# A change to a kernel

A Trainium2 kernel in Tile. Each change is traced through the code before it is run; then its result is given, and at the end why.

## The inputs

From the reference program:

~~~python
D_MODEL = 1024
BATCH = 1
SEQ = 128
DEPTH = 2
DEC_BATCH = 1
DEC_SEQ = 512
PAST_LEN = 128
GRID_W = 64
N_EVEN = (DEPTH + 1) // 2
N_ODD = DEPTH // 2
D_FF = 2816
N_MOD = 9
A_HEADS = 4
A_DK = 128
A_DV = 128
A_W = A_HEADS * A_DK
B_HEADS = 4
B_DK = 64
B_DV = 128
B_QK = B_HEADS * B_DK
B_V = B_HEADS * B_DV
GATE_RANK = 16
GLA_TAU = 16.0
CHUNK = 64
AB_SPLIT = (A_W, A_W, A_W, A_W, A_W, B_QK, B_QK, B_V, B_V, GATE_RANK, GATE_RANK)
AB_IN = sum(AB_SPLIT)
AB_OUT = A_W + B_V
C_HEADS = 16
C_KV_HEADS = 4
C_GROUPS = C_HEADS // C_KV_HEADS
C_HEAD_DIM = 64
C_Q = C_HEADS * C_HEAD_DIM
C_KV = C_KV_HEADS * C_HEAD_DIM
C_SPLIT = (C_Q, C_KV, C_KV)
C_IN = C_Q + 2 * C_KV
WINDOW = 128
BLOCK = 128
ROPE_AXIS_DIM = C_HEAD_DIM // 2
ROPE_FREQS = ROPE_AXIS_DIM // 2
ROPE_BASE = 10000.0
ALPHA = (2.0 * DEPTH) ** 0.25
BETA = (8.0 * DEPTH) ** -0.25
LN_EPS = 1e-5
RMS_EPS = 1e-6
NEG_BIG = -1e30
kernel_name = "hybrid_hgrn2_gla_swa_prefix_dit_step"
~~~

The reference program's inputs, by name, type and shape:

~~~text
x_prompt: float32 [1, 128, 1024]
x_sample: float32 [1, 512, 1024]
state_hgrn: float32 [1, 1, 2, 4, 128, 128]
state_gla: float32 [1, 1, 2, 4, 64, 128]
cache_k: float32 [1, 1, 128, 4, 64]
cache_v: float32 [1, 1, 128, 4, 64]
c: float32 [1, 1024]
c_ctx: float32 [1024]
w_mod: float32 [2, 1024, 9216]
b_mod: float32 [2, 9216]
ln_g: float32 [2, 3, 1024]
ln_b: float32 [2, 3, 1024]
ffn_w1: float32 [2, 2, 1024, 2816]
ffn_w3: float32 [2, 2, 1024, 2816]
ffn_w2: float32 [2, 2, 2816, 1024]
w_in_ab: float32 [1, 1024, 4128]
hgrn_lb: float32 [2, 2, 512]
gla_gate_up: float32 [1, 2, 16, 256]
gla_gate_b: float32 [1, 2, 256]
norm_a: float32 [1, 128]
norm_b: float32 [1, 128]
w_out_ab: float32 [1, 1024, 1024]
w_qkv_c: float32 [1, 1024, 1536]
sink_c: float32 [1, 16]
w_out_c: float32 [1, 1024, 1024]
~~~

## The kernel

This version passes the check below. Parts that the changes do not touch are left out, as marked.

~~~python
import math
from contextlib import ExitStack, nullcontext
import numpy as np
import concourse.bass as bass
import concourse.tile as tile
from concourse import mybir
from concourse._compat import with_exitstack
F32 = mybir.dt.float32
F32R = mybir.dt.float32r
BF16 = mybir.dt.bfloat16
U8 = mybir.dt.uint8
AF = mybir.ActivationFunctionType
ALU = mybir.AluOpType
AX = mybir.AxisListType
P = 128
D = 1024
KT = D // P
NTT = 5
NTOK = NTT * P
FF = 2816
FT = FF // P
ALPHA = 4.0 ** 0.25
LN_EPS = 1e-5
RMS_EPS = 1e-6
DOWN = {1: (0, 1), 3: (2,), 4: (3, 4), 6: (5, 6), 8: (7, 8), 10: (9, 10)}
DOWN_DIRECT = {4: (0, 1, 2, 3), 9: (4, 5, 6, 7, 8), 10: (9, 10)}
PLAIN = 2
HALF = NTOK // 2
NCH = NTOK // 64
@with_exitstack
def tile_backbone(ctx, tc, A):
    nc = tc.nc
    PS = bass.MemoryType.PSUM
    const = ctx.enter_context(tc.tile_pool(name="const", bufs=1))
    xp = ctx.enter_context(tc.tile_pool(name="xp", bufs=1))
    hp = ctx.enter_context(tc.tile_pool(name="hp", bufs=1))
    gp = ctx.enter_context(tc.tile_pool(name="gp", bufs=1))
    lnp = ctx.enter_context(tc.tile_pool(name="lnp", bufs=2))
    rawp = ctx.enter_context(tc.tile_pool(name="rawp", bufs=2))
    wp = ctx.enter_context(tc.tile_pool(name="wp", bufs=4))
    sm = ctx.enter_context(tc.tile_pool(name="sm", bufs=4))
    pst = ctx.enter_context(tc.tile_pool(name="pst", bufs=2, space=PS))
    def cload(name, shape, src, dt=F32):
        t = const.tile(shape, dt, name=name)
        nc.gpsimd.dma_start(t, src)
        return t
    self32 = lnp.tile([4, 2, P], F32, tag="hf", name="self32")
    nc.sync.dma_start(self32, A["sel"])
    ident = cload("ident", [P, P], A["ident"])
    x = [xp.tile([P, D], F32, name=f"x{t}") for t in range(NTT)]
    sel = const.tile([4, 2, P], F32R, name="sel")
    nc.scalar.copy(sel, self32)
    mhalf = const.tile([P, 8], F32, name="mhalf")
# ... lines 54 to 56 left out
    modc = [const.tile([P, 2, 72], F32, name=f"modc{l}") for l in range(2)]
    state = {}
    def after_pow(on=True):
        return tc.issue_after(state["pow"]) if on and "pow" in state else nullcontext()
    def pow_mhalf(dst, src, n):
        state["pow"] = nc.gpsimd.tensor_tensor(dst, src, mhalf[:, 0:n], op=ALU.pow).ins
    def split(raw, dst):
        nc.scalar.copy(dst[:, 0], raw)
        nc.vector.tensor_tensor(dst[:, 1], raw, dst[:, 0].bitcast(F32), op=ALU.subtract)
    def wunit(src, pool=None):
        raw = rawp.tile([P, D], F32, tag="raw", name="raw")
        nc.sync.dma_start(raw, src)
        w = (pool or wp).tile([P, 2, D], F32R, tag="w", name="w")
        split(raw, w)
        return w
    def mm3(out, lhi, llo, rhi, rlo, start, stop, **kw):
        nc.tensor.matmul(out, lhi, rhi, start=start, stop=False, **kw)
        nc.tensor.matmul(out, lhi, rlo, start=False, stop=False, **kw)
        nc.tensor.matmul(out, llo, rhi, start=False, stop=stop, **kw)
    hcur = {}
    def new_h():
        hcur["h"] = hp.tile([P, 2, KT, NTOK], F32R, tag="h", name="h")
    def mod_dot(l, ch, raw, cb, mp, vs=(0, 1)):
        for v in vs:
            j = mp.tile([P, D], BF16, tag="junk", name="junk")
            nc.vector.scalar_tensor_tensor(j, raw, 1.0, cb[v], op0=ALU.mult, op1=ALU.mult,
                                           accum_out=modc[l][:, v, ch:ch + 1])
    def mod_chunk(l, ch, cb, mp):
        raw = lnp.tile([P, D], F32, tag="hf", name="mraw")
        with after_pow():
            nc.sync.dma_start(raw, A["wmod"][l, ch])
        mod_dot(l, ch, raw, cb, mp)
    def mod_part_done(l, part):
        sl = slice(part * 8, part * 8 + 8)
        for v in range(2):
            nc.vector.tensor_tensor(modc[l][:, v, sl], modc[l][:, v, sl], bmod[:, l, sl], op=ALU.add)
    def gate_tile(l, part, half, pool=None):
        g = gp.tile([P, 2, D], F32, tag="gate", name="gate")
        gs = sm.tile([P, 8, 2, 2], F32R, tag="gs", name="gs", bufs=1)
# ... lines 96 to 99 left out
        for q in range(2):
            if pool is None:
                row = lnp.tile([4, 512], F32R, tag="hf", name="grow")
            else:
                row = pool.tile([4, 512], F32R, tag="junk", name="grow")
            pt = pst.tile([4, 512], F32, tag="t", name="gpt")
# ... lines 106 to 109 left out
            for v in range(2):
                ps = pst.tile([P, 512], F32, tag="t", name="gps")
# ... lines 112 to 114 left out
    abc = [const.tile([P, 2, 2, KT], F32, name=f"abc{i}") for i in range(2)]
    def affine_cols(i, l, part_shift, part_scale, ln):
        ab = abc[i]
        for v in range(2):
            s = modc[l][:, v, part_scale * 8:part_scale * 8 + 8]
            sh = modc[l][:, v, part_shift * 8:part_shift * 8 + 8]
            gcol, bcol = lncol[:, 0, ln], lncol[:, 1, ln]
            nc.vector.scalar_tensor_tensor(ab[:, v, 0], s, 1.0, gcol, op0=ALU.add, op1=ALU.mult)
            nc.vector.scalar_tensor_tensor(ab[:, v, 1], s, 1.0, bcol, op0=ALU.add, op1=ALU.mult)
            nc.vector.tensor_tensor(ab[:, v, 1], ab[:, v, 1], sh, op=ALU.add)
        return ab
    def to_hidden(t, src, ab, quarters=(0, 1)):
        v = 1 if t == 4 else 0
        h = hcur["h"]
        sl = slice(t * P, (t + 1) * P)
        hf = lnp.tile([P, KT, P], F32, tag="hf", name="hf")
        for q in quarters:
            ps = pst.tile([P, 4, P], F32, tag="t", name="trps")
# ... lines 133 to 146 left out
    def ln_rows(ln, pool, tag, bufs):
        rows = []
        for i in range(2):
            t = pool.tile([P, D], F32, tag=tag, name="lnbc", bufs=bufs)
            nc.gpsimd.dma_start(t, A["lnrow"][ln, i].unsqueeze(0).to_broadcast([P, D]))
            rows.append(t)
        return rows
    stats = {}
    def half_stats(t, dh):
        if t not in stats:
            stats[t] = sm.tile([P, 2, 6], F32, tag=f"bst{t}", name=f"bst{t}", bufs=1)
        nc.vector.bn_stats(stats[t][:, dh], x[t][:, dh * 512:(dh + 1) * 512])
    def layer_norm(t, ab, rows=None, out=None, hidden=True):
        xt = x[t]
        mv = sm.tile([P, 2], F32, tag="mv", name="mv")
        ve = sm.tile([P, 1], F32, tag="ve", name="ve")
# ... lines 163 to 165 left out
        else:
            nm = sm.tile([P, 1], F32, tag="nmr", name="nmr")
            j = rows[2].tile([P, D], BF16, tag="junk", name="junk")
# ... lines 169 to 171 left out
            j = rows[2].tile([P, D], BF16, tag="junk", name="junk")
            nc.scalar.activation(j, xt, AF.Square, bias=nm, accum_out=mv[:, 1:2])
            nc.vector.tensor_scalar(ve, mv[:, 1:2], 1.0 / D, LN_EPS, op0=ALU.mult, op1=ALU.add)
        rs = sm.tile([P, 1], F32, tag="rs", name="rs")
        pow_mhalf(rs, ve, 1)
        if out is None:
            nm = sm.tile([P, 1], F32, tag="nmr", name="nmr")
# ... lines 179 to 197 left out
    def ln_affine(ln):
        rows = {}
        def one(i, t):
            if i not in rows:
                rows[i] = lnp.tile([P, D], F32, tag="hf", name="lnbc")
                nc.sync.dma_start(rows[i], A["lnrow"][ln, i].unsqueeze(0).to_broadcast([P, D]))
            for h in range(2):
                sl = slice(h * 512, h * 512 + 512)
                nc.vector.tensor_tensor(x[t][:, sl], x[t][:, sl], rows[i][:, sl], op=(ALU.mult, ALU.add)[i])
        return [lambda i=i, t=t: one(i, t) for i in range(2) for t in range(NTT)]
    def fold(t, dh, ps, gate, first, last, eng=None):
        sl = slice(dh * 512, dh * 512 + 512)
        v = 1 if t == 4 else 0
        tmp = sm.tile([P, 512], F32, tag="ftmp", name="ftmp", bufs=2)
        state["dve"] = nc.vector.tensor_tensor(tmp, ps, gate[:, v, sl], op=ALU.mult).ins
        if first:
            nc.vector.scalar_tensor_tensor(x[t][:, sl], x[t][:, sl], ALPHA, tmp, op0=ALU.mult, op1=ALU.add)
        else:
            (eng or nc.vector).tensor_tensor(x[t][:, sl], x[t][:, sl], tmp, op=ALU.add)
        if last:
            half_stats(t, dh)
    def start(cp, gq, psu, raws, product):
        early = {(0, 4): 0, (1, 1): 1, (1, 2): 2}
        crow = lnp.tile([4, D], F32, tag="hf", name="crow")
        nc.sync.dma_start(crow, A["crow"])
        cc = sm.tile([P, KT, 2], F32, tag="cc", name="cc", bufs=1)
        nc.scalar.dma_start(cc, A["ccol"])
        flat = [wp.tile([P, 2, D], F32R, tag="w", name="wst").rearrange("p a b -> p (a b)") for _ in range(4)]
        flat += [gq.tile([P, 2 * 2 * NTOK], F32R, tag="g", name="gst")[:, :2 * D] for _ in range(4)]
# ... lines 227 to 241 left out
        for v in range(2):
            t = cp.tile([P, D], F32, tag="cb", name="cb", bufs=2)
            for q in range(2):
                ps = psu.tile([P, 512], F32, tag="u", name="cbps")
# ... lines 246 to 251 left out
        for q in range(2):
            ps = psu.tile([P, 512], F32, tag="u", name="mps")
# ... lines 254 to 259 left out
            row = lnp.tile([2, 512], F32, tag="hf", name="mrow")
            nc.scalar.copy(row, ps[0:2])
            pt = pst.tile([P, 4, 2], F32, tag="t", name="mpt")
# ... lines 263 to 276 left out
    lbr = const.tile([P, 2, 2, 4], F32, name="lbr")
    nc.gpsimd.dma_start(lbr, A["hgrn_lb"])
    lb = const.tile([P, 2, 2, 4], F32, name="lb")
    mx = sm.tile([P, 2, 4], F32, tag="lbm", name="lbm")
# ... lines 281 to 288 left out
    def ffn_direct(li, gate_spec, fillers, nxt, ln):
        with ExitStack() as c2:
            rawp2 = c2.enter_context(tc.tile_pool(name="rawp2", bufs=2))
            gq = c2.enter_context(tc.tile_pool(name="gq", bufs=6))
            et = c2.enter_context(tc.tile_pool(name="et", bufs=2))
            cp = c2.enter_context(tc.tile_pool(name="cp", bufs=1))
            psu = c2.enter_context(tc.tile_pool(name="psu", bufs=6, space=PS))
            cb = []
            for v in range(2 if li > 0 else 0):
                t = cp.tile([P, D], F32, tag="cb", name="cb", bufs=2)
# ... lines 299 to 304 left out
            def rawtile(src):
                count["raw"] += 1
                t = (rawp if count["raw"] % 4 in (1, 2) else rawp2).tile([P, D], F32, tag="raw", name="raw")
                nc.sync.dma_start(t, src)
                return t
            def first_raws(j):
                for i in range(2):
                    first[i, j] = rawtile(A["w13"][li, 0, i, j])
            def wsplit(raw, home=None):
                if home is None:
                    w = wp.tile([P, 2, D], F32R, tag="w", name="w")
                else:
                    w = home.tile([P, 2, 2, NTOK], F32R, tag="g", name="gw").rearrange("p a b c -> p (a b c)")
                    w = w[:, :2 * D].rearrange("p (a b) -> p a b", a=2)
                split(raw, w)
                return w
            NP = FT // 2
# ... lines 322 to 325 left out
            def step(n):
                at["n"] += n
                with tc.issue_after(state["dve"]):
                    while todo and (ntodo - len(todo)) * (3 * NP - 4 - late) < ntodo * at["n"]:
                        todo.pop(0)(cb, cp)
            def up(p, gt):
                ws, banks = {}, {}
                h = hcur["h"]
                def unit(i, j):
                    if (i, j) not in ws:
                        ws[i, j] = wsplit(first[i, j] if (p, li) == (0, 0) else rawtile(A["w13"][li, p, i, j]))
                    return ws[i, j]
                def part(g, i, j):
                    w = unit(i, j)
                    for m in range(2):
                        if j == 0:
                            banks[g, i, m] = psu.tile([P, 512], F32, tag="u", name="aps")
                        for k in range(4):
                            o = m * 512 + k * P
                            r = h[:, :, 4 * j + k, g * HALF:(g + 1) * HALF]
                            mm3(banks[g, i, m][:, :HALF], w[:, 0, o:o + P], w[:, 1, o:o + P], r[:, 0], r[:, 1],
                                j + k == 0, j == 1 and k == 3)
# ... lines 348 to 366 left out
                for n, (g, i) in enumerate(order):
                    for j in range(1 if n < early else 0, 2):
                        part(g, i, j)
                    v = et.tile([P, HALF], F32, tag="s", name="s")
# ... lines 371 to 378 left out
            def mms(bank, w, g, t, start, stop):
                for i in range(2):
                    o = i * 512
                    mm3(bank, g[:, 0, i, t * P:(t + 1) * P], g[:, 1, i, t * P:(t + 1) * P],
                        w[:, 0, o:o + 512], w[:, 1, o:o + 512], start and i == 0, stop and i == 1)
            def down(pairs, gs):
                n = len(pairs)
                for dh in range(2):
                    banks = [psu.tile([P, 512], F32, tag="u", name="bps") for _ in range(NTT)]
# ... lines 388 to 396 left out
            def down_last(pairs, gs):
# ... lines 398 to 404 left out
                for t in range(NTT):
                    for dh in range(2):
                        bank = psu.tile([P, 512], F32, tag="u", name="bps")
# ... lines 408 to 414 left out
            def product(n):
                if n == 0:
                    gts[0] = gq.tile([P, 2, 2, NTOK], F32R, tag="g", name="g")
                    ups[0] = up(0, gts[0])
                next(ups[0])
            if li == 0:
                cb = start(cp, gq, psu, first_raws, product)
            for p in range(NP):
                if p not in gts:
                    gts[p] = gq.tile([P, 2, 2, NTOK], F32R, tag="g", name="g")
# ... lines 425 to 435 left out
    def ffn_last(li, gate_spec, ln, outs):
        with ExitStack() as c2:
            rawp2 = c2.enter_context(tc.tile_pool(name="rawp2", bufs=2))
            tq = c2.enter_context(tc.tile_pool(name="tq", bufs=1))
            gq = c2.enter_context(tc.tile_pool(name="gq", bufs=2))
            et = c2.enter_context(tc.tile_pool(name="et", bufs=1))
            cp = c2.enter_context(tc.tile_pool(name="cp", bufs=1))
            psu = c2.enter_context(tc.tile_pool(name="psu", bufs=6, space=PS))
            count = {"raw": 0}
            def rawtile(src):
                count["raw"] += 1
                t = (rawp if count["raw"] % 4 in (1, 2) else rawp2).tile([P, D], F32, tag="raw", name="raw")
                nc.sync.dma_start(t, src)
                return t
            h = hcur["h"]
            tt = tq.tile([P, 6 * 4 * HALF], F32R, tag="t", name="tt").rearrange("p (j a k n) -> p j a k n", j=3, a=2, k=4)
            R = {"B11": h[:, :, 0:4, 0:HALF], "B21": h[:, :, 4:8, 0:HALF], "B22": h[:, :, 4:8, HALF:],
                 "T1": h[:, :, 0:4, HALF:], "T2": tt[:, 0], "T3": tt[:, 1], "T4": tt[:, 2]}
            def wsplit(raw):
                w = wp.tile([P, 2, D], F32R, tag="w", name="w")
                split(raw, w)
                return w
            def temp(tag="m"):
                return et.tile([P, HALF], F32, tag=tag, name=tag, bufs=4 if tag == "m" else 2)
# ... lines 460 to 463 left out
                    def terms(eng, a, *rest):
                        dst = temp()
                        for op, b in rest:
                            ins = eng.tensor_tensor(dst, a, b, op=op).ins
                            a = dst
                        return dst, ins
                    def fin(name, raw, eng):
                        hi = R[name][:, 0, k]
                        nc.scalar.copy(hi, raw)
                        eng.tensor_tensor(R[name][:, 1, k], raw, hi.bitcast(F32), op=sub)
# ... lines 474 to 482 left out
            def gsplit(gt, v, fi, j):
                sl = slice(j * HALF, (j + 1) * HALF)
                hi = gt[:, 0, fi, sl]
                nc.scalar.copy(hi, v)
                state["dve"] = nc.vector.tensor_tensor(gt[:, 1, fi, sl], v, hi.bitcast(F32), op=ALU.subtract).ins
            def plain(p, gt, extra):
# ... lines 489 to 493 left out
                def part(g, i, j):
                    w = ws[i, j]
                    for m in range(2):
                        if j == 0:
                            banks[g, i, m] = psu.tile([P, 512], F32, tag="u", name="aps")
                        for k in range(4):
                            o = m * 512 + k * P
                            r = h[:, :, 4 * j + k, g * HALF:(g + 1) * HALF]
                            mm3(banks[g, i, m][:, :HALF], w[:, 0, o:o + P], w[:, 1, o:o + P], r[:, 0], r[:, 1],
                                j + k == 0, j == 1 and k == 3)
# ... lines 504 to 514 left out
            def pair(p, gt, lead):
# ... lines 516 to 518 left out
                X, Y, Z = {}, {}, {}
                def comb(dst, a, b, op):
                    (nc.vector if lead else nc.gpsimd).tensor_tensor(dst, a, b, op=op)
                def prods(banks, w, name, start):
                    for m in range(2):
                        if start:
                            banks[m] = psu.tile([P, 512], F32, tag="u", name="aps")
                        r = R[name]
                        for k in range(4):
                            o = m * 512 + k * P
                            mm3(banks[m][:, :HALF], w[:, 0, o:o + P], w[:, 1, o:o + P], r[:, 0, k], r[:, 1, k],
                                start and k == 0, k == 3, skip_group_check=True)
                def add(dst, a, b, op=ALU.add):
                    nc.vector.tensor_tensor(dst, a, b, op=op)
                def hidden(a, b, i, j):
                    add(a, a, b, ALU.mult)
                    gsplit(gt, a, i, j)
                def m1_done():
                    for m in range(2):
                        nc.scalar.copy(m1[m], X[m][:, :HALF])
                def m5_done():
                    for m in range(2):
                        add(wv[m], m1[m], Z[m][:, :HALF])
                def c11():
                    v = temp("s")
                    nc.scalar.activation(v, X[0][:, :HALF], AF.Silu)
                    hidden(v, X[1][:, :HALF], 0, 0)
                def m6_done():
                    for m in range(2):
                        add(u2[m], Y[m][:, :HALF], m1[m])
                def summed(v, banks, i, j):
                    for m in range(2):
                        add(v[m], v[m], banks[m][:, :HALF])
                        if m == 0:
                            nc.scalar.activation(v[0], v[0], AF.Silu)
                    hidden(v[0], v[1], i, j)
# ... lines 555 to 591 left out
            NP = FT // 2
            def down(pairs, gs):
# ... lines 594 to 600 left out
                def part(t, dh, s):
                    if s == 0:
                        banks[t, dh] = psu.tile([P, 512], F32, tag="u", name="bps")
                    w, g = us[dh][s], gs[s]
                    for i in range(2):
                        o = i * 512
                        mm3(banks[t, dh], g[:, 0, i, t * P:(t + 1) * P], g[:, 1, i, t * P:(t + 1) * P],
                            w[:, 0, o:o + 512], w[:, 1, o:o + 512], s + i == 0, s == n - 1 and i == 1)
# ... lines 609 to 624 left out
            for p in range(NP):
                gts[p] = gt = gq.tile([P, 2, 2, NTOK], F32R, tag="g", name="g")
# ... lines 627 to 638 left out
    def mods(l, parts):
        fl = []
        for p in parts:
            for ch in range(8):
                def f(cb, cp, l=l, p=p, ch=ch):
                    mod_chunk(l, p * 8 + ch, cb, cp)
                    if ch == 7:
                        mod_part_done(l, p)
                fl.append(f)
        return fl
    def out_proj(src, blocks, gate, first, psp, tag, last=False, ab=None, home=None, ready=()):
        us = {kt: wunit(src[kt]) for kt in ready}
        order = [(t, dh) for t in range(NTT) for dh in range(2)]
        nopen = 2 if ready else 0
        banks = {}
        def part(t, dh, kts, ots, start, stop):
            if start:
                banks[t, dh] = psp.tile([P, 512], F32, tag=tag, name="ops")
            sl = slice(t * P, (t + 1) * P)
            for i, kt in enumerate(kts):
                hi, lo = ots[kt]
                mm3(banks[t, dh], hi[:, sl], lo[:, sl], us[kt][:, 0, dh * 512:dh * 512 + 512],
                    us[kt][:, 1, dh * 512:dh * 512 + 512], start and i == 0, stop and i == len(kts) - 1)
# ... lines 662 to 668 left out
        for kt in ots:
# ... lines 670 to 676 left out
    def proj_fm(w, psp, tag, evac, groups=(0, 1)):
        h = hcur["h"]
        for g in groups:
            sl = slice(g * HALF, (g + 1) * HALF)
            ps = psp.tile([P, 512], F32, tag=tag, name="pps")
            for k in range(KT):
                mm3(ps[:, :HALF], w[:, 0, k * P:(k + 1) * P], w[:, 1, k * P:(k + 1) * P],
                    h[:, 0, k, sl], h[:, 1, k, sl], k == 0, k == KT - 1)
            evac(ps[:, :HALF], g * HALF, HALF)
    def proj_tm(ws, psp, tag, evac, tiles=range(NTT)):
        h = hcur["h"]
        for t in tiles:
            ps = psp.tile([P, 512], F32, tag=tag, name="pps")
            for k in range(KT):
                w = ws[k // 4]
                o = (k % 4) * 256
                mm3(ps[:, :256], h[:, 0, k, t * P:(t + 1) * P], h[:, 1, k, t * P:(t + 1) * P],
                    w[:, 0, o:o + 256], w[:, 1, o:o + 256], k == 0, k == KT - 1)
            evac(ps[:, :256], t)
    def mixer_ab(nxt, ln):
        with ExitStack() as c2:
            c1 = c2.enter_context(tc.tile_pool(name="mc1", bufs=1))
            tp = c2.enter_context(tc.tile_pool(name="mtp", bufs=1))
            vsp = c2.enter_context(tc.tile_pool(name="vsp", bufs=1))
            c3 = c2.enter_context(ExitStack())
            ep = c3.enter_context(tc.tile_pool(name="mep", bufs=1))
            psp = c2.enter_context(tc.tile_pool(name="psp", bufs=2, space=PS))
            psc = c2.enter_context(tc.tile_pool(name="psc", bufs=2, space=PS))
            pso = c2.enter_context(tc.tile_pool(name="pso", bufs=2, space=PS))
            masks, ats = [], []
            rsm = c1.tile([P, NTOK + 64], BF16, name="rsm")
            nrm = c1.tile([P, 2], F32, name="nrm")
            gub = c1.tile([P, 2, 2], F32, name="gub")
            def setup():
                with after_pow():
                    setup_tiles()
            def setup_tiles():
                nc.gpsimd.memset(rsm, 1.0)
                nc.gpsimd.memset(rsm.rearrange("p (c t) -> p c t", t=64)[:, :, 0:1], 0.0)
                for d in range(2):
                    m = c1.tile([P, 512], U8, name=f"mk{d}")
                    mf = lnp.tile([P, 512], F32, tag="hf", name="mf")
# ... lines 719 to 721 left out
                for d in range(2):
                    a = c1.tile([P, 512], F32, name=f"ats{d}")
# ... lines 724 to 727 left out
            def scan_unit(q, k, la, d, scale):
                if d == 0:
                    nc.vector.tensor_tensor_scan(la, rsm[:, 0:NTOK], la, 0.0, op0=ALU.mult, op1=ALU.add)
                    last = 63
                else:
                    nc.vector.tensor_tensor_scan(la[:, ::-1], rsm[:, 1:NTOK + 1][:, ::-1], la[:, ::-1], 0.0,
                                                 op0=ALU.mult, op1=ALU.add)
                    last = 0
                bv = la.rearrange("p (c t) -> p c t", t=64)
                qd = tp.tile([P, NTOK], F32, tag="qd", name="qd", bufs=4)
                nc.scalar.activation(qd, la, AF.Exp, scale=scale)
                nc.vector.tensor_tensor(qd, qd, q, op=ALU.mult)
                ki = ep.tile([P, NTOK], F32, tag="ki", name="ki", bufs=2)
                nc.scalar.activation(ki, la, AF.Exp, scale=-scale)
                nc.vector.tensor_tensor(ki, ki, k, op=ALU.mult)
                eb = tp.tile([P, NCH], F32, tag="eb", name="eb", bufs=4)
                nc.scalar.activation(eb, bv[:, :, last], AF.Exp, scale=scale)
                ku = ep.tile([P, NTOK], F32, tag="ku", name="ku", bufs=1)
                nc.vector.tensor_tensor(ku.rearrange("p (c t) -> p c t", t=64),
                                        bv[:, :, last:last + 1].to_broadcast([P, NCH, 64]), bv, op=ALU.subtract)
                nc.scalar.activation(ku, ku, AF.Exp, scale=scale)
                nc.vector.tensor_tensor(ku, ku, k, op=ALU.mult)
                kt = ep.tile([P, NTT, P], F32, tag="kt", name="kt", bufs=3)
                for q4, n in ((0, 4), (4, 1)):
                    ps = pst.tile([P, 4, P], F32, tag="t", name="kps")
                    for i in range(n):
                        t = q4 + i
                        nc.tensor.transpose(ps[:, i], ku[:, t * P:(t + 1) * P], ident)
                    nc.scalar.copy(kt[:, q4:q4 + n], ps[:, :n])
                return qd, ki, kt, eb
            def intra(units, r0, rn, v, h, t0, n):
                for d in range(2):
                    qd, ki = units[d][0], units[d][1]
                    ps = psc.tile([P, 4, P], F32, tag="c", name="atps")
                    for i in range(n):
                        sl = slice((t0 + i) * P, (t0 + i + 1) * P)
                        nc.tensor.matmul(ps[:, i], ki[r0:r0 + rn, sl], qd[r0:r0 + rn, sl], start=i == 0,
                                         stop=i == n - 1, skip_group_check=True)
                    nc.vector.copy_predicated(ats[d][:, :n * P], masks[d][:, :n * P],
                                              ps[:, :n].rearrange("p a b -> p (a b)"))
                att = tp.tile([P, 4, P], F32, tag="att", name="att", bufs=2)
                nc.vector.tensor_tensor(att[:, :n].rearrange("p a b -> p (a b)"),
                                        ats[0][:, :n * P], ats[1][:, :n * P], op=ALU.add)
                o = pso.tile([P, 4, P], F32, tag="o", name="o")
                for i in range(n):
                    nc.tensor.matmul(o[:, i], att[:, i], v[:, t0 + i, h * P:(h + 1) * P], start=i == 0, stop=False,
                                     skip_group_check=True)
                return o
            def chain(order, d, S, heads, unit, done):
                _, _, kt, eb = unit
                upd_chunks = order if done is not None else order[:-1]
                upd, states = {}, {}
                for par in range(2):
                    cs = [c for c in upd_chunks if c % 2 == par]
                    ps = psc.tile([P, 4, P], F32, tag="c", name="ups")
                    rows = slice(par * 64, par * 64 + 64)
                    for i, c in enumerate(cs):
                        for (r0, rn, h, v) in heads:
                            nc.tensor.matmul(ps[r0:r0 + rn, i], kt[rows, c // 2, r0:r0 + rn],
                                             v[rows, c // 2, h * P:(h + 1) * P],
                                             start=i == 0, stop=i == len(cs) - 1, skip_group_check=True)
                        upd[c] = ps[:, i]
                for c in order:
                    states[c] = S
                    if c in upd:
                        Sn = tp.tile([P, P], F32, tag="S", name="Sn", bufs=11)
                        if S is None:
                            nc.vector.tensor_copy(Sn, upd[c])
                        else:
                            nc.vector.scalar_tensor_tensor(Sn, S, eb[:, c:c + 1], upd[c], op0=ALU.mult, op1=ALU.add)
                        S = Sn
                if done is not None:
                    done(d, S)
                return states
            def inter(order, states, heads, unit, outs, t0):
                for c in order[::-1]:
                    if states[c] is None:
                        continue
                    for (r0, rn, h, v), o in zip(heads, outs):
                        p0 = (c % 2) * 64
                        nc.tensor.matmul(o[p0:p0 + 64, c // 2 - t0], unit[0][r0:r0 + rn, c * 64:c * 64 + 64],
                                         states[c][r0:r0 + rn], start=False, stop=False, skip_group_check=True)
            def finish(o, t0, n, h, sg, w, hi, lo):
                sq = tp.tile([P, 4, P], F32, tag="att", name="sq", bufs=2)
                nc.scalar.activation(sq[:, :n], o[:, :n], AF.Square)
                ss = sm.tile([P, 4], F32, tag="ss", name="ss")
                nc.vector.tensor_reduce(ss[:, :n], sq[:, :n], op=ALU.add, axis=AX.X)
                nc.vector.tensor_scalar(ss[:, :n], ss[:, :n], 1.0 / P, RMS_EPS, op0=ALU.mult, op1=ALU.add)
                rs = sm.tile([P, 4], F32, tag="rs4", name="rs4")
                pow_mhalf(rs[:, :n], ss[:, :n], n)
                on = tp.tile([P, 4, P], F32, tag="att", name="on", bufs=2)
                nc.vector.tensor_tensor(on[:, :n], o[:, :n], rs[:, :n].unsqueeze(2).to_broadcast([P, n, P]),
                                        op=ALU.mult)
                nc.vector.tensor_tensor(on[:, :n], on[:, :n], sg[:, t0:t0 + n, h * P:(h + 1) * P], op=ALU.mult)
                tps = pst.tile([P, 4, P], F32, tag="t", name="otps")
                for i in range(n):
                    nc.tensor.transpose(tps[:, i], on[:, i], ident)
                sl = slice(t0 * P, (t0 + n) * P)
                src = tps[:, :n].rearrange("p a b -> p (a b)")
                nc.scalar.activation(hi[:, sl], src, AF.Copy, scale=w)
                nc.vector.scalar_tensor_tensor(lo[:, sl], src, w, hi[:, sl].bitcast(F32), op0=ALU.mult,
                                               op1=ALU.subtract)
# ... lines 830 to 833 left out
            ots = {}
            un = {}
            opened = {}
            st0 = {}
            keep = {}
            def silu(dst, ps):
                nc.scalar.activation(dst, ps, AF.Abs)
                nc.scalar.activation(dst, dst, AF.Exp, scale=-1.0)
                nc.scalar.activation(dst, dst, AF.Ln, bias=1.0)
                nc.vector.scalar_tensor_tensor(dst, ps, 0.0, dst, op0=ALU.min, op1=ALU.subtract)
                nc.scalar.activation(dst, dst, AF.Exp)
                return nc.vector.tensor_tensor(dst, dst, ps, op=ALU.mult).ins
            def V(pi):
                v = vsl[pi] = vsp.tile([P, NTT, 256], F32, tag="vv", name="v", bufs=3)
                ws = [wunit(A["win_tm"][pi * 4 + i]) for i in range(2)]
                def value_evac(ps, t):
                    if pi >= 2:
                        nc.scalar.copy(v[:, t], ps)
                        return
                    with tc.issue_after(silu(v[:, t], ps)):
                        if pi == 1:
                            aff[5 + t]()
                proj_tm(ws, psp, "p", value_evac)
            def SG(pi):
                sg = sgl[pi] = vsp.tile([P, NTT, 256], F32, tag="vv", name="sg", bufs=3)
                ws = [wunit(A["win_tm"][pi * 4 + 2 + i]) for i in range(2)]
                def gate_evac(ps, t):
                    with tc.issue_after(silu(sg[:, t], ps)):
                        if pi == 0:
                            aff[t]()
                proj_tm(ws, psp, "p", gate_evac)
            def PA(h):
                s0 = tp.tile([P, 2, P], F32, tag="s0", name="s0", bufs=2)
# ... lines 867 to 869 left out
                for d in range(2):
                    w = wunit(A["win_fm"][h * 3 + d])
                    f = tp.tile([P, NTOK], F32, tag="f", name="f", bufs=2)
                    mn = ep.tile([P, NTOK], F32, tag="ku" if d == 0 else "q", name="mn", bufs=1)
                    def ev(ps, o, n, f=f, mn=mn):
                        nc.scalar.activation(f[:, o:o + n], ps, AF.Abs)
                        nc.vector.tensor_scalar(mn[:, o:o + n], ps, 0.0, None, op0=ALU.min)
# ... lines 877 to 887 left out
                for d in range(2):
# ... lines 889 to 895 left out
                    k = tp.tile([P, NTOK], F32, tag="k", name="k", bufs=2)
# ... lines 897 to 900 left out
                q = ep.tile([P, NTOK], F32, tag="q", name="q", bufs=1)
# ... lines 902 to 905 left out
            def PB(pj):
                s0 = tp.tile([P, 2, P], F32, tag="s0", name="s0", bufs=2)
# ... lines 908 to 911 left out
                gup = ep.tile([P, 2, P], F32, tag="gup", name="gup", bufs=1)
                nc.gpsimd.dma_start(gup, A["gate_up"][:, :, pj * P:(pj + 1) * P].rearrange("s p n -> p s n"))
                if pj == 0:
                    w = wunit(A["win_fm"][16])
                    keep["bz"] = lnp.tile([P, NTOK], F32, tag="hf", name="bz")
                    proj_fm(w, psp, "p", lambda ps, o, n: nc.scalar.copy(keep["bz"][:, o:o + n], ps))
                las, mns = [], []
                for d in range(2):
                    la = tp.tile([P, NTOK], F32, tag="f", name="la", bufs=2)
                    mn = ep.tile([P, NTOK], F32, tag="ku" if d == 0 else "q", name="mn", bufs=1)
                    for g in range(2):
                        sl = slice(g * HALF, (g + 1) * HALF)
                        ps = psp.tile([P, 512], F32, tag="p", name="lps")
# ... lines 925 to 937 left out
                k = tp.tile([P, NTOK], F32, tag="k", name="k", bufs=2)
                proj_fm(w, psp, "p", lambda ps, o, n: nc.scalar.copy(k[:, o:o + n], ps))
                w = wunit(A["win_fm"][12 + pj * 2])
                q = ep.tile([P, NTOK], F32, tag="q", name="q", bufs=1)
                proj_fm(w, psp, "p", lambda ps, o, n: nc.scalar.activation(q[:, o:o + n], ps, AF.Copy, scale=0.125))
                un[4 + pj] = [scan_unit(q, k, las[d], d, 1.0 / 16.0) for d in range(2)]
            def heads_of(u):
                if u < 4:
                    return [(0, P, u % 2, vsl[u // 2])]
                return [(0, 64, 0, vsl[u - 2]), (64, 64, 1, vsl[u - 2])]
            def saver(u):
                def save(d, S):
                    if u < 4:
                        nc.gpsimd.dma_start(A["new_hgrn"][d, u], S)
                    else:
                        o = 2 * (u - 4)
                        nc.gpsimd.dma_start(A["new_gla"][d, o:o + 2].rearrange("h p e -> (h p) e"), S)
                return save
            def C(u, sample):
                t0, n, order = (0, 4, samp) if sample else (4, 1, prom)
                heads = heads_of(u)
                outs = [intra(un[u], r0, rn, v, h, t0, n) for (r0, rn, h, v) in heads]
                states = [chain(order[d], d, st0[u][:, d] if sample else None, heads, un[u][d],
                                None if sample else saver(u)) for d in range(2)]
                for d in range(2):
                    inter(order[d], states[d], heads, un[u][d], outs, t0)
                opened[u, sample] = outs
            def F(u, sample):
                pi = u // 2 if u < 4 else u - 2
                t0, n = (0, 4) if sample else (4, 1)
                if pi not in ots:
                    ots[pi] = {}
                    tags = ("f", "k", "f", "k") if pi == 3 else ("ot",) * 4
                    for h in range(2):
                        ots[pi][2 * pi + h] = [tp.tile([P, NTOK], F32R, tag=tags[2 * h + i], name="ot",
                                                       bufs=2 if pi == 3 else 4) for i in range(2)]
                for (r0, rn, h, v), o in zip(heads_of(u), opened.pop((u, sample))):
                    finish(o, t0, n, h, sgl[pi], nrm[:, pi // 2:pi // 2 + 1], *ots[pi][2 * pi + h])
            def DD(pi):
                for _ in out_proj(A["wout_ab"], lambda: ots[pi], keep["gate"], pi == 0, psp, "p"):
                    pass
            def CF(u, sample):
                C(u, sample)
                F(u, sample)
            PA(0)
            keep["gate"] = gate_tile(0, 5, False)
            V(0)
            SG(0)
            C(0, True)
            F(0, True)
            CF(0, False)
            PA(1)
            C(1, True)
            V(1)
            F(1, True)
            CF(1, False)
            PA(2)
            DD(0)
            C(2, True)
            SG(1)
            F(2, True)
            CF(2, False)
            PA(3)
            C(3, True)
# ... lines 1002 to 1020 left out
            keep["home"] = c3.enter_context(tc.tile_pool(name="wlast", bufs=2))
            for _ in last:
                pass
    def mixer_c(nxt, ln):
        with ExitStack() as c2:
            c1 = c2.enter_context(tc.tile_pool(name="cc1", bufs=1))
            tp = c2.enter_context(tc.tile_pool(name="ctp", bufs=1))
            psu = c2.enter_context(tc.tile_pool(name="psu", bufs=6, space=PS))
            tab = c1.tile([P, 2, 4, 64], F32, name="tab")
            nc.gpsimd.dma_start(tab, A["rope"])
            mkl = tp.tile([P, 2, P], F32, tag="qst", name="mkl", bufs=1)
            nc.gpsimd.dma_start(mkl, A["mask_c"])
            mk = c1.tile([P, 2, P], BF16, name="mk")
            nc.vector.tensor_copy(mk, mkl)
            idb = c1.tile([P, P], BF16, name="idb")
            nc.vector.tensor_copy(idb, ident)
            idr = c1.tile([P, P], F32R, name="idr")
            nc.vector.tensor_copy(idr, ident)
            snk = c1.tile([P, 2, 16], F32, name="snk")
            nc.gpsimd.dma_start(snk[:, 0], A["sink"].unsqueeze(0).to_broadcast([P, 16]))
            nc.vector.tensor_scalar(snk[:, 1], snk[:, 0], -1.0, None, op0=ALU.mult)
            kS = c1.tile([P, 4, 2, 6, P], F32R, name="kS")
            vt = c1.tile([P, 6, 256], F32, name="vt")
            POS = {0: 0, 1: 1, 2: 2, "c": 3, 3: 4, "p": 5}
            def rope(dst, ps, t):
                cos = tab[:, 0, t:t + 1].to_broadcast([P, 4, 64])
                nc.vector.tensor_tensor(dst, ps, cos, op=ALU.mult)
                tmp = tp.tile([P, 4, 64], F32, tag="rt", name="rt", bufs=2)
                s5 = ps.rearrange("p h (a z f) -> p h a z f", a=2, z=2)
                d5 = tmp.rearrange("p h (a z f) -> p h a z f", a=2, z=2)
                sn = tab[:, 1, t].rearrange("p (a z f) -> p a z f", a=2, z=2)
                for z in range(2):
                    nc.vector.tensor_tensor(d5[:, :, :, z], s5[:, :, :, 1 - z],
                                            sn[:, :, z].unsqueeze(1).to_broadcast([P, 4, 2, 16]), op=ALU.mult)
                nc.vector.tensor_tensor(dst, dst, tmp, op=ALU.add)
            def keys(kr, pos):
                ks = tp.tile([P, 4, 2, P], F32R, tag="pr", name="kst", bufs=2)
                nc.scalar.copy(ks[:, :, 0, 0:64], kr)
                nc.scalar.copy(ks[:, :, 1, 64:128], kr)
                nc.vector.tensor_tensor(ks[:, :, 0, 64:128], kr, ks[:, :, 0, 0:64].bitcast(F32), op=ALU.subtract)
                nc.scalar.copy(ks[:, :, 1, 0:64], ks[:, :, 0, 64:128].bitcast(F32))
                for q in range(2):
                    ps = pst.tile([P, 4, P], F32R, tag="t", name="ktp")
                    for i in range(4):
                        nc.tensor.transpose(ps[:, i], ks[:, q * 2 + i // 2, i % 2], idr)
                    nc.scalar.copy(kS[:, q * 2:q * 2 + 2, :, pos],
                                   ps.rearrange("p (a b) e -> p a b e", a=2))
            kc = tp.tile([P, 4, 64], F32, tag="kr", name="kc", bufs=2)
# ... lines 1069 to 1072 left out
            def k_evac(ps, t):
                kr = tp.tile([P, 4, 64], F32, tag="kr", name="kr", bufs=2)
                pv = ps.rearrange("p (h e) -> p h e", h=4)
                aff[t]()
                if t < 4:
                    rope(kr, pv, t)
                    keys(kr, POS[t])
                else:
                    nc.scalar.copy(kr, pv)
                    nc.gpsimd.dma_start(A["new_k"], kr)
                    keys(kr, POS["p"])
            def v_evac(ps, t):
                nc.scalar.copy(vt[:, t], ps)
                aff[5 + t]()
                if t == 4:
                    nc.gpsimd.dma_start(A["new_v"].rearrange("p h e -> p (h e)"), vt[:, 4])
# ... lines 1089 to 1095 left out
            def stage_a(u):
# ... lines 1097 to 1100 left out
                ps = psu.tile([P, 512], F32, tag="u", name="qps")
# ... lines 1102 to 1107 left out
                qr = tp.tile([P, 4, 64], F32, tag="qr", name="qr", bufs=1)
# ... lines 1109 to 1112 left out
                qs = tp.tile([P, 4, P], F32R, tag="qst", name="qst", bufs=1)
# ... lines 1114 to 1116 left out
            def stage_a2(u):
                qs = qsts.pop(u)
                tps = pst.tile([P, 4, P], F32R, tag="t", name="qtp")
                for i in range(4):
                    nc.tensor.transpose(tps[:, i], qs[:, i], idr)
                qSs[u] = tp.tile([P, 4, P], F32R, tag="qS", name="qS", bufs=3)
                nc.scalar.copy(qSs[u], tps)
            def stage_b(u, e):
                j, t = divmod(u, NTT)
                blks = blocks[t]
                W = len(blks) * P
# ... lines 1128 to 1134 left out
                pr = tp.tile([P, 2, 512], F32, tag="pr", name="pr", bufs=2)
                prs[u, e] = pr
                mx = sm.tile([P, 2], F32, tag="mx", name="mx")
                banks = []
                for i in range(2):
                    ps = psu.tile([P, 512], F32, tag="u", name="sps")
# ... lines 1141 to 1156 left out
                nm = sm.tile([P, 2], F32, tag="nm", name="nm")
                nc.vector.scalar_tensor_tensor(nm, mx, -0.125, nsk, op0=ALU.mult, op1=ALU.min)
                es = sm.tile([P, 2], F32, tag="es", name="es")
                nc.vector.tensor_tensor(es, psk, nm, op=ALU.add)
                nc.scalar.activation(es, es, AF.Exp)
                rsum = sm.tile([P, 2], F32, tag="rsum", name="rsum")
# ... lines 1163 to 1169 left out
            def stage_c(u, e):
                nb = len(blocks[u % NTT])
                pr = prs.pop((u, e))
                pT = tp.tile([P, 4, 2, P], F32, tag="pT", name="pT", bufs=3)
                for i in range(2):
                    tps = psu.tile([P, 4, P], F32, tag="u", name="ptp")
                    for c in range(nb):
                        nc.tensor.transpose(tps[:, c], pr[:, i, c * P:(c + 1) * P], ident)
                    nc.scalar.copy(pT[:, :nb, i], tps[:, :nb])
                pTu[u, e] = pT
            def stage_c2(u):
# ... lines 1181 to 1184 left out
                po = psu.tile([P, 512], F32, tag="u", name="po")
# ... lines 1186 to 1191 left out
                ot = tp.tile([P, 2, 2, P], F32R, tag="ot", name="ot", bufs=2)
# ... lines 1193 to 1195 left out
            def stage_d(u):
# ... lines 1197 to 1203 left out
                for dh in range(2):
                    ps = psu.tile([P, 512], F32, tag="u", name="ops")
# ... lines 1206 to 1211 left out
            NU = 4 * NTT
# ... lines 1213 to 1233 left out
    outs = [A["y_sample"][t * P:(t + 1) * P, :] for t in range(4)] + [A["y_prompt"]]
# ... lines 1235 to 1240 left out
_OUTS = [("y_prompt", (128, 1024)), ("y_sample", (512, 1024)), ("new_hgrn", (2, 4, 128, 128)),
         ("new_gla", (2, 4, 64, 128)), ("new_k", (128, 4, 64)), ("new_v", (128, 4, 64))]
def _layout(i):
# ... lines 1244 to 1262 left out
    def fm(c0, n=P):
        u = np.zeros((D, P), np.float32)
        u[:, :n] = w[:, c0:c0 + n]
        return u.reshape(KT, P, P).transpose(1, 0, 2).reshape(P, D)
    def tm(m, c0):
        u = m[:, c0:c0 + 256].reshape(2, 4, P, 256).transpose(0, 2, 1, 3).reshape(2, P, D)
        return [u[0], u[1]]
# ... lines 1270 to 1305 left out
    a["mask_fb"] = f(np.stack([np.tile(same & (m <= l), (1, 4)), np.tile(same & (m >= l), (1, 4))]))
# ... lines 1307 to 1317 left out
def kernel(**inputs):
# ... lines 1319 to 1322 left out
    A = {}
    for name, arr in _layout({k: np.asarray(v) for k, v in inputs.items()}).items():
        arrays[f"in_{name}"] = arr
        A[name] = nc.dram_tensor(f"in_{name}", arr.shape, mybir.dt.from_np(arr.dtype), kind="ExternalInput").ap()
    for name, shape in _OUTS:
        A[name] = nc.dram_tensor(f"out_{name}", shape, F32, kind="ExternalOutput").ap()
# ... lines 1329 to 1336 left out
~~~

## The check

Each version is built for the chip and then run in the instruction-level simulator with its race detector on. The run must end, and the outputs must be finite and agree with the reference within bounds. A version can fail by a data race, a semaphore race, a deadlock, NaN or inf, wrong values, a read of memory that it has not written, or a refusal by the build. The simulator fills memory that was never written with NaN and refuses most reads of bytes that still belong to an earlier tile. Tile gives a tile its slot at its first write; tiles of one tag take their slots in the order in which the code first writes them, while other ready work may be reordered; a deadlock over slots is found when the kernel is built.

## Change 1, to the kernel above

~~~diff
--- before.py
+++ after.py
@@ -756,41 +756,52 @@
                     nc.scalar.copy(kt[:, q4:q4 + n], ps[:, :n])
                 return qd, ki, kt, eb
             def intra(units, r0, rn, v, h, t0, n):
-                for d in range(2):
+                banks = [psc.tile([P, 4, P], F32, tag="c", name="atps") for _ in range(2)]
+                ins = None
+                for d in (1, 0):
                     qd, ki = units[d][0], units[d][1]
-                    ps = psc.tile([P, 4, P], F32, tag="c", name="atps")
-                    for i in range(n):
-                        sl = slice((t0 + i) * P, (t0 + i + 1) * P)
-                        nc.tensor.matmul(ps[:, i], ki[r0:r0 + rn, sl], qd[r0:r0 + rn, sl], start=i == 0,
-                                         stop=i == n - 1, skip_group_check=True)
+                    with tc.issue_after(ins) if ins else nullcontext():
+                        for i in range(n):
+                            sl = slice((t0 + i) * P, (t0 + i + 1) * P)
+                            last = nc.tensor.matmul(banks[d][:, i], ki[r0:r0 + rn, sl], qd[r0:r0 + rn, sl],
+                                                    start=i == 0, stop=i == n - 1, skip_group_check=True).ins
+                    ins = last
+                for d in (1, 0):
                     nc.vector.copy_predicated(ats[d][:, :n * P], masks[d][:, :n * P],
-                                              ps[:, :n].rearrange("p a b -> p (a b)"))
+                                              banks[d][:, :n].rearrange("p a b -> p (a b)"))
                 att = tp.tile([P, 4, P], F32, tag="att", name="att", bufs=2)
                 nc.vector.tensor_tensor(att[:, :n].rearrange("p a b -> p (a b)"),
                                         ats[0][:, :n * P], ats[1][:, :n * P], op=ALU.add)
                 o = pso.tile([P, 4, P], F32, tag="o", name="o")
-                for i in range(n):
-                    nc.tensor.matmul(o[:, i], att[:, i], v[:, t0 + i, h * P:(h + 1) * P], start=i == 0, stop=False,
-                                     skip_group_check=True)
-                return o
+                def put():
+                    for i in range(n):
+                        nc.tensor.matmul(o[:, i], att[:, i], v[:, t0 + i, h * P:(h + 1) * P], start=i == 0,
+                                         stop=False, skip_group_check=True)
+                return o, put
             def chain(order, d, S, heads, unit, done):
                 _, _, kt, eb = unit
                 upd_chunks = order if done is not None else order[:-1]
                 upd, states = {}, {}
-                for par in range(2):
+                banks = [psc.tile([P, 4, P], F32, tag="c", name="ups") for _ in range(2)]
+                ins = None
+                for par in (1, 0):
                     cs = [c for c in upd_chunks if c % 2 == par]
-                    ps = psc.tile([P, 4, P], F32, tag="c", name="ups")
+                    ps = banks[par]
                     rows = slice(par * 64, par * 64 + 64)
-                    for i, c in enumerate(cs):
-                        for (r0, rn, h, v) in heads:
-                            nc.tensor.matmul(ps[r0:r0 + rn, i], kt[rows, c // 2, r0:r0 + rn],
-                                             v[rows, c // 2, h * P:(h + 1) * P],
-                                             start=i == 0, stop=i == len(cs) - 1, skip_group_check=True)
-                        upd[c] = ps[:, i]
+                    with tc.issue_after(ins) if ins else nullcontext():
+                        for i, c in enumerate(cs):
+                            for (r0, rn, h, v) in heads:
+                                last = nc.tensor.matmul(ps[r0:r0 + rn, i], kt[rows, c // 2, r0:r0 + rn],
+                                                        v[rows, c // 2, h * P:(h + 1) * P],
+                                                        start=i == 0, stop=i == len(cs) - 1,
+                                                        skip_group_check=True).ins
+                            upd[c] = ps[:, i]
+                    ins = last if cs else ins
+                state["ups"] = ins
                 for c in order:
                     states[c] = S
                     if c in upd:
-                        Sn = tp.tile([P, P], F32, tag="S", name="Sn", bufs=11)
+                        Sn = tp.tile([P, P], F32, tag="S", name="Sn", bufs=14)
                         if S is None:
                             nc.vector.tensor_copy(Sn, upd[c])
                         else:
@@ -805,8 +816,10 @@
                         continue
                     for (r0, rn, h, v), o in zip(heads, outs):
                         p0 = (c % 2) * 64
-                        nc.tensor.matmul(o[p0:p0 + 64, c // 2 - t0], unit[0][r0:r0 + rn, c * 64:c * 64 + 64],
-                                         states[c][r0:r0 + rn], start=False, stop=False, skip_group_check=True)
+                        ins = nc.tensor.matmul(o[p0:p0 + 64, c // 2 - t0], unit[0][r0:r0 + rn, c * 64:c * 64 + 64],
+                                               states[c][r0:r0 + rn], start=False, stop=False,
+                                               skip_group_check=True).ins
+                return ins
             def finish(o, t0, n, h, sg, w, hi, lo):
                 sq = tp.tile([P, 4, P], F32, tag="att", name="sq", bufs=2)
                 nc.scalar.activation(sq[:, :n], o[:, :n], AF.Square)
@@ -959,8 +972,13 @@
                 outs = [intra(un[u], r0, rn, v, h, t0, n) for (r0, rn, h, v) in heads]
                 states = [chain(order[d], d, st0[u][:, d] if sample else None, heads, un[u][d],
                                 None if sample else saver(u)) for d in range(2)]
-                for d in range(2):
-                    inter(order[d], states[d], heads, un[u][d], outs, t0)
+                with tc.issue_after(state["ups"]):
+                    for _, put in outs:
+                        put()
+                outs = [o for o, _ in outs]
+                ins = inter(order[1], states[1], heads, un[u][1], outs, t0)
+                with tc.issue_after(ins):
+                    inter(order[0], states[0], heads, un[u][0], outs, t0)
                 opened[u, sample] = outs
             def F(u, sample):
                 pi = u // 2 if u < 4 else u - 2
~~~

### Trace

1. The diff, hunk by hunk.
   - `intra`: two PSUM tiles of tag "c" (pool `psc`, bufs=2) are named before the loop. Score matmuls run d=1 then d=0 under `issue_after`. The two `copy_predicated` follow as d=1, d=0. The matmuls into `o` (tag "o", `pso`, bufs=2) move into a closure `put`.
   - `chain`: two "c" tiles, par 1 before par 0, with an `issue_after`. `state["ups"]` keeps the last update matmul. Tag "S" in `tp` goes from bufs=11 to bufs=14.
   - `inter`: returns its last matmul.
   - `C`: the puts go after `state["ups"]`, then inter for d=1, then inter for d=0 behind it.

2. Names and closures. `put` is defined once per `intra` call, so it captures that call's `o`, `att`, `v`, `h`, `t0`, `n`. `C` runs `for _, put in outs` and then rebinds `outs` to the plain tiles, so `inter` and `F` (`opened.pop`) get tiles. In `chain`, `last` is set in the inner loop whenever `cs` is non-empty. Sample: `order[:-1]` has 7 chunks, split 4 and 3. Prompt: chunks 8 and 9, one per parity. No name is read unset.

3. Does `inter` always return an instruction? Prompt starts with S None, so the first chunk of the order has `states[c]` None and is skipped, but the second chunk has the first Sn. One matmul per head is issued, so `ins` exists. Sample starts from `st0`, and all 8 chunks issue.

4. PSUM slots of tag "c". `intra` head 0: d=1 takes slot 0 and d=0 takes slot 1, each released by its `copy_predicated`. Head 1 (u>=4) reuses both. `chain` d=0: par 1 takes slot 0, par 0 slot 1, released by the Sn instructions. `chain` d=1 then takes both. Can a slot wait on something that waits on it? The Sn ops need only `upd`, the previous S, `eb` and an S slot. No "c" writer needs `o`. This closes provided the S slots suffice.

5. S slots. Sample: 7 Sn in chain d=0 and 7 in chain d=1. All inter matmuls now follow the puts, which follow the last update of d=1, and inter d=0 also follows inter d=1. No d=0 tile is free before the d=1 states are made, so 14 are needed, and 14 are given. Tiles of the preceding prompt unit (4 Sn) leave through earlier inter matmuls and the gpsimd DMAs, which depend on nothing later. No cycle.

6. Tag "att", bufs=2. Two heads hold two `att` tiles from the add until `put`. Does the chain write an "att" tile in between? It does not; the next writers are `sq` and `on` in `finish`, which follow `C` in the code. The puts need `pso` slots freed by an earlier `F`; in the printed calls each F precedes the next C. Some calls are left out, but within each of the two tags the order in which o and att tiles are demanded is unchanged. Closed for the printed lines.

7. Accumulation bits on `o`. Put i=0 has `start=True`, which by the Trainium skill's PSUM page clears the bits of the whole bank in the written quadrants. Put writes 128 partitions, so all four. The inter matmuls have `start=False`. Could one precede put i=0? Its region overlaps the puts' bank, so the tracked write order of the same tile keeps it behind, and PE matmuls complete in program order. The d=1/d=0 exchange only permutes an fp32 sum.

8. Row tiles. Update matmuls with rows 0:64 and 64:128 write different banks (par 0, par 1). Bank reuse by the other chain passes through VectorE reads. In `inter`, head 0 (rows 0:64) writes `outs[0]` and head 1 (rows 64:128) writes `outs[1]`, different banks. The two heads' `start` at i=0 in `chain` touch partitions 0-63 and 64-127, different quadrants. Operands are those used before, with the same shapes. Closed.

9. Space. PSUM stays at 2+2+2+2 = 8 banks. SBUF grows by 3 x 512 = 1536 bytes per partition. Is there room during `mixer_ab`? Large outer pools: x 5x4096 = 20480; h 2x8x640x4 = 40960; gate 8192; lnp 8192; rawp 8192; wp 4x8192 = 32768. Sum 118784.

10. Outer small tiles. const: ident 512, sel 1024, mhalf 32, modc 1152, abc 256, lbr and lb 128, giving 3104. `bmod[:, l, sl]` spans 2x72 floats, 576 more; `lncol` is also there, its shape unseen, and is taken as 0. Total 3680. sm: gs 128, bst 5x48 = 240, mv 32, ve, nmr and rs 48, ftmp 4096, cc 64, lbm 128, ss and rs4 128, mx, nm, es and rsum 128, giving 4992. Outer total 127456.

11. Mixer pools. mc1: rsm 1408, nrm 8, gub 16, masks 1024, ats 4096 = 6552. mtp: qd 10240, eb 160, att 4096, S 14x512 = 7168, s0 2048, f 5120, k 5120, ot 4x2560 = 10240, giving 44192. vsp 3x5120 = 15360. mep: ki 5120, ku 2560, kt 7680, q 2560, gup 1024 = 18944. Mixer total 85048; overall 212504.

12. The limit is 224 - 16, about 208 KiB, as the Trainium skill's SBUF page gives it. The unpadded margin is a few hundred bytes before `lncol` and unseen tags. Allocation is padded, and at a 32-byte grain the small tiles grow: nrm and gub 40, mv 96, ve, nmr and rs 336, bst 80, ss and rs4 128, mx, nm, es and rsum 384, eb 96; together 1160. The sum becomes 213664, several hundred bytes over. With `lncol` for six norms (384) it is 1056 over.

13. Check against the passing code. With 11 slots the padded sum with `lncol` is 214048 - 1536 = 212512, which fits with 480 bytes left. One more S slot costs 512. So 11 is the largest count that fits under this reckoning, which agrees with an odd constant below the 14 tiles that a sample unit produces. All counted pools (`mtp`, `mep`, `vsp`, `mc1` and the outer ones) are open at once; `c3` closes only before "wlast". The diff frees nothing.

14. Weighing. The new order traces clean: slots, accumulation bits and closures close, the riskiest being the deferred `put` holding `att`, closed by 14 S slots. The fault found is the growth of "S" by 1536 bytes where about 480 remain. It would be met while pools are laid out, before any instruction runs. Uncertainty lies in the padding grain and the left-out tiles. The forecast is a refusal for lack of SBUF space.

Verdict before the run: the build refuses it (chance of passing: 27 in 100).

### Result

The version was refused by the build.

~~~text
ValueError: Not enough space for pool "mep" with 18.5 kb per partition, max_allocated=0 in MemoryType.SB. There was 17.3125 kb per partition left
  Pool allocated at kernel.py:702
  line 1348, in kernel: tile_backbone(tc, A)
~~~

## Trying a fix

Steps 13 and 14 found it: "S" at `bufs=14` adds 1.5 KiB to `mtp`, so `mep`, 18.5 kb in step 11's list, meets 17.3125 kb, 1.1875 short. The deferred puts need all 14; dropping one 2.5 KiB "kt" slot suffices, since one unit uses two.

~~~diff
--- before.py
+++ after.py
@@ -748,5 +748,5 @@
                 nc.scalar.activation(ku, ku, AF.Exp, scale=scale)
                 nc.vector.tensor_tensor(ku, ku, k, op=ALU.mult)
-                kt = ep.tile([P, NTT, P], F32, tag="kt", name="kt", bufs=3)
+                kt = ep.tile([P, NTT, P], F32, tag="kt", name="kt", bufs=2)
                 for q4, n in ((0, 4), (4, 1)):
                     ps = pst.tile([P, 4, P], F32, tag="t", name="kps")
~~~

`mep` falls to 16 kb against 17.3125 kb, and "wlast" likely needs 16 kb there too. The next unit's `kt` now waits for both prompt chains of the unit before; its `ki`, with two slots, already waits for that unit's scores. In the printed calls those chains come earlier in the code. The risk is a left-out call order that closes a slot cycle, or a fault of the new matmul order hidden until now. A pass is likely. Chance of passing: 83 in 100.

The patched version passed the check.

The run confirms that the pools now fit and that two "kt" slots serve, the left-out calls included; the patched version was not run on a chip. It cures the fault and keeps the whole change, giving up the third `kt` slot's chance to prepare the next unit early. "The deferred puts need all 14" is false: they wait for `state["ups"]`, which needs at most the d=0 states. The "wlast" size rests on left-out lines; the pass shows only that it fits.

## Why change 1 failed

Every SBUF pool open at once is charged for its tags times their `bufs`, whether or not the slots are in use together, and the build refuses a pool that does not fit in what the others leave. Before the change 320 bytes were left after `mep`, less than one 512-byte "S" slot, so the old count of 11 kept these lines within the space. It is the d=0 inter matmuls, held behind those of d=1, that can ask for more.

On a chip. The build refuses this version, so no program exists and nothing reaches a chip.

The trace in hindsight. Steps 9 to 13 decided it: `mep` was rightly summed at 18944 bytes and the growth at 1536.

Step 13 is false in "fits with 480 bytes left": the message gives 17728 + 1536 - 18944 = 320. Step 12's "With `lncol` for six norms (384) it is 1056 over" is false as well: the message gives 1216. The printed lines do not account for the 160 bytes between them; the size of `lncol` was a guess. Step 13's conclusion that 11 is the largest count stands for the pools as they were, since 320 is under 512.

Step 14 is false in "about 480 remain", since 320 do, and in "closed by 14 S slots": the `put` calls wait for `state["ups"]`, which needs the d=0 states at most, and what covers the `att` tiles is their own two slots, as step 6 says. Step 5's "so 14 are needed" holds only if the d=1 inter matmuls keep code order, and no run shown tests a smaller count with this order.

The failing build stopped before the order of steps 2 to 8 could be tested. The patched version keeps that order and the 14 slots, and its pass bears out their conclusion that slots, bits and closures close.

To carry over. When a change raises a tag's `bufs` or enlarges a tile in a kernel whose pools nearly fill SBUF, add up every pool open at once, padded, and compare the growth with the spare bytes. If the change also reorders, check whether the new issue order is what makes the extra slots necessary.
